# A change to a kernel

A Trainium2 kernel in raw Bass. Each change is traced through the code before it is run; then its result is given, and at the end why.

## The inputs

From the reference program:

~~~python
D_MODEL = 1024
BATCH = 1
SEQ = 256
DEPTH = 1
HG_HEADS = 8
HG_KEY_DIM = 128
HG_VAL_DIM = D_MODEL // HG_HEADS
HG_KEY = HG_HEADS * HG_KEY_DIM
HG_VAL = HG_HEADS * HG_VAL_DIM
HG_CHUNK = 64
SG_GROUPS = 8
SG_GROUP_DIM = 64
SG_WIDTH = SG_GROUPS * SG_GROUP_DIM
SG_CHUNK = 128
FFN_HIDDEN = ((8 * D_MODEL // 3 + 255) // 256) * 256
PLE_DIM = 256
EPS = 1e-6
IN_SPLITS = (HG_KEY, HG_KEY, HG_KEY, HG_VAL, HG_VAL, SG_WIDTH, SG_WIDTH, D_MODEL, D_MODEL)
N_IN = HG_KEY * 3 + HG_VAL * 2 + SG_WIDTH * 2 + D_MODEL * 2
DEPTH_2 = 2
N_MIXERS = 2
FOURIER_GROUPS = 4
FOURIER_GROUP_DIM = D_MODEL // FOURIER_GROUPS
RET_HEADS = 4
RET_QK_DIM = D_MODEL // RET_HEADS
RET_V_DIM = 2 * RET_QK_DIM
RET_CHUNK = 128
ROPE_BASE = 10000.0
D_FF = -(-8 * D_MODEL // (3 * 256)) * 256
_drawn_inputs = setup_inputs
def setup_inputs(seed=0):
    out = dict(first_inputs(seed))
    for name, value in second_inputs(seed + 1).items():
        if name != "x":
            out[name + "_2"] = value
    return out
def setup_inputs(seed=0):
    import zlib
    import numpy as np
    out = dict(_drawn_inputs(seed))
    spreads = {}
    factors = {'sg_b': 2.684,
     'sg_ln_b': 5.742,
     'b_ada_2': 6.359,
     'norm_mix_g_2': 8.0,
     'norm_ffn_g_2': 8.0,
     'final_norm_g_2': 2.824,
     'b_ada_final_2': 4.281}
    for name, (base, spread) in spreads.items():
        noise = np.random.default_rng([zlib.crc32(name.encode()), seed]).standard_normal(out[name].shape)
        drawn = base * np.exp(spread * noise) if base else spread * noise
        out[name] = __import__('jax').numpy.asarray(drawn.astype(out[name].dtype))
    for name, factor in factors.items():
        out[name] = (out[name] * factor).astype(out[name].dtype)
    return out
~~~

## The kernel

This version passes the check below. Parts that the changes do not touch are left out, as marked.

~~~python
from contextlib import ExitStack
import concourse.bass as bass
from concourse import mybir
F32 = mybir.dt.float32
F32R = mybir.dt.float32r
U8 = mybir.dt.uint8
ALU = mybir.AluOpType
ACT = mybir.ActivationFunctionType
AX = mybir.AxisListType
P = 128
S = 256
TT = S // P
D = 1024
KT = D // P
# ... lines 15 to 17 left out
HEADS = 8
HH = HEADS // 2
RH = 4
RV = 512
# ... lines 22 to 28 stand in the diff
STAGES = [("zu", 2), ("zv", 2), ("qa", 2), ("fa", 2), ("ba", 2), ("zi", 4), ("zg", 4),
          ("qb", 2), ("fb", 2), ("bb", 2), ("ga", 4), ("gb", 4), ("wb", 2), ("wa", 4),
          ("wout", 4), ("ple", 1), ("ffn0", 2 * GROUPS), ("down0", GROUPS), ("pleg", 4),
          ("fo", 4), ("ffn1", 2 * GROUPS), ("down1", GROUPS), ("rva", 4), ("rq", 4), ("rk", 4), ("rvb", 4),
          ("rg", 8), ("ro", 8), ("ffn2", 2 * GROUPS), ("down2", GROUPS)]
W0 = {}
NW = 0
for _name, _n in STAGES:
    W0[_name] = NW
# ... lines 38 to 40 left out
BANKS = 4
# ... lines 42 to 63 left out
ORDER = stream_order()
# ... lines 65 to 72 left out
def plan_psum():
    use, u = {}, 0
    for name, n in [("zu", 1), ("zv", 1), ("qa", 1), ("fa", 1), ("ba", 1), ("zi", 2), ("zg", 2),
                    ("qb", 1), ("fb", 1), ("bb", 1), ("ga", 2), ("gb", 2), ("wb", 2), ("wa", 2),
                    ("wout", 2), ("ffn0", GROUPS), ("down0", 2), ("pleg", 2),
                    ("fo", 2), ("ffn1", GROUPS), ("down1", 2), ("rva", 2), ("rq", 2), ("rk", 2), ("rvb", 2),
                    ("rg", 4), ("ro", 2), ("ffn2", GROUPS), ("down2", 2)]:
# ... lines 80 to 86 stand in the diff
             ("h0", GROUPS, "split"), ("tx", 4, "split"),
             ("norm2", 2, "norm"), ("dft1", 4, "split"),
             ("norm2b", 2, "norm"), ("rows0", 2, "row_copied"), ("dft1b", 4, "split"),
             ("norm3", 4, "norm"), ("h1", GROUPS, "split"), ("rows1", 2, "row_copied"),
             ("norm4", 4, "norm"), ("sc", 4, "sc_read"), ("rows2", 2, "row_copied"),
             ("av", 8, "av_read"), ("ty", 8, "split"), ("norm5", 4, "norm"),
             ("h2", GROUPS, "split"), ("rows3", 2, "row_copied"), ("rows4", 2, "row_copied"), ("rows5", 2, "row_copied")]
    for name, n, kind in table:
        jobs[name] = k
        for _ in range(n):
# ... lines 97 to 100 left out
            sem = {"norm": ("norm_read", "norm_act")[half], "split": "lo_done"}.get(kind, kind)
# ... lines 102 to 108 left out
USE, JOB, RELEASE, SPLIT = plan_psum()
def tile_job(name, t, half=0):
    if name == "norm0":
        return JOB[name] + 2 * half + t
    return (JOB[name + "b"] if name in ("norm1", "norm2") and t else JOB[name] + 2 * t) + half
PIECES = 4
# ... lines 115 to 117 left out
RQ = {}
NRQ = 0
for _name, _n in [("norm0", 2), ("ln", 2), ("pva", 2), ("pvb", 2), ("mix", 4), ("ffn", 2),
                  ("norm2", 2), ("norm3", 2), ("norm4", 2), ("av", 8), ("norm5", 2), ("norm6", 2)]:
    RQ[_name] = NRQ
# ... lines 123 to 126 left out
def program(nc, stream, x, pT, cols, rows, sg_wT, masks, ident, dft, rot, decay, out):
    with ExitStack() as ctx:
        base = (nc.sbuf_base + 255) // 256 * 256
        def sb(name, kb, shape, dt=F32):
            return nc.alloc_sbuf_tensor_at(name, shape, dt, offset=int(base + kb * 1024))
        raw = sb("raw", 0, [P, RAW, 2048])
        w_hi = sb("w_hi", 24, [P, WS, 2048], F32R)
        w_lo = sb("w_lo", 56, [P, WS, 2048], F32R)
        ht = [sb("ht_hi", 96, [P, KT, S], F32R), sb("ht_lo", 104, [P, KT, S], F32R)]
        gt = [sb("gt_hi", 112, [P, FT, S], F32R), sb("gt_lo", 134, [P, FT, S], F32R)]
        xres = sb("xres", 156, [P, TT, D])
        xn = sb("xn", 164, [P, TT, D])
        idn = sb("idn", 172, [P, P])
        ones_r = sb("ones", 172.5, [P, P], F32R)
        ones = ones_r[:].bitcast(F32)
# ... lines 142 to 144 left out
        lbt = sb("lbt", 174.75, [P, 5, 16])
        expo = sb("expo", 175.125, [P, 4])
        st = sb("st", 175.25, [P, NRQ, 3, 4])
        bn = sb("bn", 177, [P, 2, 6])
# ... lines 149 to 154 stand in the diff
        zg = sb("zg", 185.25, [P, TT, D])
        hgrow = sb("hgrow", 201.25, [P, 2, 512])
        msk = sb("msk", 205.25, [P, 8, P], U8)
        sgw = sb("sgw", 185.25, [P, HEADS, P])
        vg = sb("vg", 189.25, [P, TT, 512])
        lnrow = sb("lnrow", 193.25, [P, 2, 512])
        qf = sb("qf", 112, [P, HH, S])
# ... lines 162 to 200 left out
        pair = [ctx.enter_context(nc.psum_tensor(f"pair{i}", [P, 2, 512], F32)) for i in range(2)]
        tp = [ctx.enter_context(nc.psum_tensor(f"tp{i}", [P, 512], F32)) for i in range(BANKS)]
        warm = tp[BANKS - 1]
        sems = {}
        def sem(name):
            if name not in sems:
                sems[name] = ctx.enter_context(nc.semaphore(name))
# ... lines 208 to 214 stand in the diff
        half_ready = sem("half_ready")
        evac = [sem("evac0"), sem("evac1")]
        tp_done = sem("tp_done")
        t_hi = sem("t_hi")
        lo_done = sem("lo_done")
        norm_read = sem("norm_read")
        norm_act = sem("norm_act")
        crow_in = sem("crow_in")
        ss_done = sem("ss_done")
        ms_done = sem("ms_done")
        rstd_done = sem("rstd_done")
        xn_done = sem("xn_done")
        x_ready = sem("x_ready")
        x_in = [sem("x_in0"), sem("x_in1")]
# ... lines 229 to 273 left out
        def colv(name, i, n=1):
            return col[:, COLS[name] + i:COLS[name] + i + n]
        def mixed(gr):
            return pair[(USE["fo"] + gr // 2) % 2][:, gr % 2, :]
        def at_least(eng, s, value):
            if value > 0:
                eng.wait_ge(s, value)
# ... lines 281 to 296 stand in the diff
            for n, (t, a, b) in enumerate([(0, 0, D)] + [(1, a, b) for a, b in LAST]):
                sp.wait_ge(out_ready, n + 1)
                sp.dma_start(out[t, :, a:b], outb[:, t, a:b]).then_inc(out_done, 16)
            sp.wait_ge(out_done, 64)
        @block.gpsimd
        def _(pool):
# ... lines 303 to 306 left out
            def rsqrt(q, n=1, w=1):
                for r in range(q, q + n):
                    pool.wait_ge(ms_done, r + 1)
                    g.tensor_tensor(st[:, r, 2, 0:w], st[:, r, 1, 0:w], expo[:, 0:w], ALU.pow).then_inc(rstd_done, 1)
# ... lines 311 to 313 left out
            pool.dma_start(lnrow[:, 0, :], rows[0:1, 0:512].to_broadcast([P, 512])).then_inc(sgu_in, 16)
            pool.dma_start(lnrow[:, 1, :], rows[0:1, 512:1024].to_broadcast([P, 512])).then_inc(sgu_in, 16)
            pool.wait_ge(hi_done, pieces_done(5))
            pool.dma_start(crow[:], rows[4:5, :].to_broadcast([P, D])).then_inc(crow_in, 16)
            pool.dma_start(hgrow[:].rearrange("p a b -> p (a b)"), rows[1:2, :].to_broadcast([P, D])).then_inc(hg_in, 16)
# ... lines 319 to 322 left out
            pool.wait_ge(tp_done, JOB["ta"] + 4)
            pool.dma_start(prow[:].rearrange("p a b -> p (a b)"),
                           rows[2:4, :].rearrange("(o a) b -> o (a b)", o=1).to_broadcast([P, 2 * D])).then_inc(prow_in, 16)
            for t in range(TT):
                pool.wait_ge(tp_done, JOB["tm"] + 2 * t + 2)
                pool.dma_start(xres[:, t, :], x[:, t, :]).then_inc(x_again[t], 16)
# ... lines 329 to 336 left out
            pool.wait_ge(tp_done, JOB["rows1"] + 2)
# ... lines 338 to 344 left out
        def _(pe):
            def passes(a, b):
                return [(a[1], b[0]), (a[0], b[0]), (a[0], b[1])]
            wsp = (w_hi, w_lo)
            def wait_chunk(w):
                pe.wait_ge(raw_done, pieces_done(AT_RAW["w", w]))
            def claim_pair(use):
                if use >= 2:
                    wait_evac(pe, use - 2)
            def claim(k):
# ... lines 355 to 361 stand in the diff
                                       b[:, w % WS, k * 512:(k + 1) * 512],
                                       start=(c == 0 and k == 0 and n == 0), stop=(c == 1 and k == 3 and n == 2))
                if t == TT - 1:
                    mm.then_inc(w_used, 1)
# ... lines 366 to 371 left out
            def wide(w, use):
                for c in range(2):
                    wide_chunk(w + c, use, c)
# ... lines 375 to 385 left out
            def turned_head(w, use, norm, split):
                for c in range(4):
                    wait_chunk(w + c)
                    if c < 2:
                        wait_split(split, c + 1)
                    if c % 2 == 0:
                        claim_pair(use + c // 2)
                    wide_part(w + c, use + c // 2, c % 2, 0)
                    if c == 2:
                        norm()
                for c in range(4):
                    if c < 2:
                        wait_split(split, 3 + c)
                    wide_part(w + c, use + c // 2, c % 2, 1)
# ... lines 400 to 422 left out
            def outer_by_pieces(w, n, use, src, before, after):
                def part(c, t, a0, b0, dst, first=0):
# ... lines 425 to 466 left out
            def turn(k, srcs):
                claim(k)
                for n, a in enumerate(srcs):
                    mm = pe.transpose(tp[k % BANKS][:, n * P:(n + 1) * P], a, idn[:])
                mm.then_inc(tp_done, 1)
            def turn_tile(name, src, t, ready, n):
                def go():
                    pe.wait_ge(ready, n)
                    for half in range(2):
                        turn(tile_job(name, t) + half,
                             [src[:, t, (4 * half + k) * P:(4 * half + k + 1) * P] for k in range(4)])
                return go
# ... lines 479 to 493 left out
            def ffn(name, jobs, norm, split):
                turned_head(W0[name], USE[name], norm, split)
                hidden(name, jobs, 0)
                for j in range(FIRST, GROUPS):
                    wide(W0[name] + 2 * j, USE[name] + j)
                    hidden(name, jobs, j - 1)
            def down(name, jobs, after, last=False):
# ... lines 501 to 503 left out
                after = {(0, 1): lambda: hidden(name.replace("down", "ffn"), jobs, GROUPS - 1), **after}
# ... lines 505 to 523 left out
            def levels(half, name):
                job = JOB["pa" if half == 0 else "pb"]
                for lv in range(8):
# ... lines 527 to 530 left out
                    for s in range(2):
# ... lines 532 to 536 left out
                        mm.then_inc(tp_done, 1)
            def across(half):
# ... lines 539 to 541 left out
                for s in range(2):
# ... lines 543 to 548 left out
                    mm.then_inc(tp_done, 1)
            def values(half):
                pe.wait_ge(sem("p_copied"), 16 * half + 16)
                pe.wait_ge(sem("off_copied"), 2 * half + 2)
                for t in range(TT):
                    k = JOB["pva" if half == 0 else "pvb"] + t
                    claim(k)
                    for hd in range(HH):
                        for s in range(2):
                            mm = pe.matmul(tp[k % BANKS][:, hd * P:(hd + 1) * P], at[:, s, hd, t * P:(t + 1) * P],
                                           vv[:, s, (HH * half + hd) * P:(HH * half + hd + 1) * P],
                                           start=(s == 0), stop=(s == 1))
                    mm.then_inc(tp_done, 1)
# ... lines 562 to 570 stand in the diff
                    piece = PIECES * c + k + 1
                    if t == 0:
                        pe.wait_ge(hi_done, piece)
                    if k == 0:
# ... lines 575 to 587 stand in the diff
                    mm.then_inc(w_used, 1)
            def keep_warm(n):
# ... lines 590 to 605 stand in the diff
                    if name == "ba" and c == 0:
                        pe.wait_ge(ln_done, 2)
                        pe.wait_ge(sgu_in, 48)
                        for t in range(TT):
                            k = JOB["sgu"] + t
# ... lines 611 to 614 left out
                            mm.then_inc(tp_done, 1)
# ... lines 616 to 630 left out
            outer(W0["wb"], 2, USE["wb"], lambda part, k, t: bt[part][:, t, k * P:(k + 1) * P],
                  after={(0, 0): lambda: across(1), (1, 0): lambda: values(1),
                         (0, 1): turn_tile("ta", zg, 0, a_out, 3)})
            outer(W0["wa"], 4, USE["wa"], tiles(gt),
                  before={(0, 0): lambda: wait_split("ta", 2), (0, 1): lambda: wait_split("ta", 4)},
                  after={(1, 0): turn_tile("ta", zg, 1, a_out, 4),
                         (0, 1): turn_tile("tm", ga, 0, merged, 1)})
            outer(W0["wout"], 4, USE["wout"], tiles(ht),
                  before={(0, 0): lambda: wait_split("tm", 2), (0, 1): lambda: wait_split("tm", 4)},
                  after={(1, 0): turn_tile("tm", ga, 1, merged, 2),
                         (2, 1): turn_tile("norm1", xn, 0, xn_done, 3)})
            embed()
            ffn("ffn0", "h0", turn_tile("norm1", xn, 1, xn_done, 4), "norm1")
            down("down0", "h0", after={(GROUPS - 2, 1): turn_tile("tx", xres, 0, x_ready, 3)})
            outer(W0["pleg"], 4, USE["pleg"], tiles(ht),
                  before={(0, 0): lambda: wait_split("tx", 2), (0, 1): lambda: wait_split("tx", 4)},
                  after={(2, 0): turn_tile("tx", xres, 1, x_ready, 4),
                         (2, 1): turn_tile("norm2", xn, 0, xn_done, 5)})
            pe.wait_ge(cs_done, 1)
            def features(name, t, normed):
                for gr in range(4):
                    k = JOB[name] + gr
                    if gr % 2 == 0:
                        wait_split(normed, 1 + gr // 2)
                    claim(k)
                    for d in range(2):
                        for n, (a, b) in enumerate(passes(ht, cs)):
                            mm = pe.matmul(tp[k % BANKS][:, 0:2 * HALF].rearrange("p (a b) -> p a b", a=2),
# ... lines 659 to 661 left out
                    mm.then_inc(tp_done, 1)
            def tokens(name, t, groups):
                for gr in groups:
                    wait_split(name, gr + 1)
                    for m in range(2):
                        for part in range(2):
                            for o, (a, b) in enumerate(passes(tt, cs)):
                                mm = pe.matmul(mixed(gr)[:, m * S:(m + 1) * S],
                                               a[:, t, gr, part * HALF + m:part * HALF + m + P],
                                               b[:, t, (2 - m) * part * S:((2 - m) * part + 1) * S],
                                               start=(t == 0 and m == 0 and part == 0 and o == 0),
                                               stop=(t == 1 and m == 1 and part == 1 and o == 2))
                    if t:
                        mm.then_inc(mix_done, 1)
            features("dft1", 0, "norm2")
            wait_evac(pe, USE["pleg"])
            wait_evac(pe, USE["pleg"] + 1)
            tokens("dft1", 0, (0, 1))
            turn_tile("norm2", xn, 1, xn_done, 6)()
            tokens("dft1", 0, (2, 3))
            gate_rows("rows0", 1)
            features("dft1b", 1, "norm2b")
            tokens("dft1b", 1, range(4))
            outer(W0["fo"], 4, USE["fo"], tiles(ht),
                  before={(c, 0): lambda c=c: pe.wait_ge(mix_lo, max(c + 1, 2)) for c in range(4)},
                  after={(1, 1): turn_tile("norm3", xn, 0, xn_done, 7)})
            ffn("ffn1", "h1", turn_tile("norm3", xn, 1, xn_done, 8), "norm3")
            down("down1", "h1", after={(4, 1): lambda: gate_rows("rows1", 2),
                                       (GROUPS - 3, 1): turn_tile("norm4", xn, 0, xn_done, 9)})
            turned_head(W0["rva"], USE["rva"], turn_tile("norm4", xn, 1, xn_done, 10), "norm4")
            for name in ("rq", "rk"):
                for c in range(4):
                    feat(W0[name] + c, USE[name] + c // 2, c % 2)
            for c in range(4):
                wide_chunk(W0["rvb"] + c, USE["rvb"] + c // 2, c % 2)
                if c == 1:
                    pe.wait_ge(rot_done, 4)
                if c:
                    for hd in ((), (0,), (1, 2), (3,))[c]:
# ... lines 701 to 706 left out
                        mm.then_inc(tp_done, 1)
            gate_rows("rows2", 3, dgb)
            def turn_head(hd):
                pe.wait_ge(y_done, hd + 1)
                for t in range(TT):
                    turn(JOB["ty"] + 2 * hd + t, [gg[:, t, (4 * hd + k) * P:(4 * hd + k + 1) * P] for k in range(4)])
            for c in range(8):
                wide_chunk(W0["rg"] + c, USE["rg"] + c // 2, c % 2)
                if c == 0:
                    wait_evac(pe, USE["rvb"])
                    wait_evac(pe, USE["rvb"] + 1)
                    pe.wait_ge(ar_done, RH)
                if c < RH:
                    for t in range(TT):
                        k = JOB["av"] + 2 * c + t
                        claim(k)
                        for s in range(2):
                            for n, (a, b) in enumerate([(ar_lo, vr_hi[:, s, c * RV:(c + 1) * RV]),
                                                        (ar_hi, vr_hi[:, s, c * RV:(c + 1) * RV]), (ar_hi, vr_lo[c][:, s, :])]):
                                mm = pe.matmul(tp[k % BANKS][:], a[:, c, s, t * P:(t + 1) * P], b,
                                               start=(s == 0 and n == 0), stop=(s == 1 and n == 2))
                        mm.then_inc(tp_done, 1)
                elif c > RH:
                    turn_head(c - RH - 1)
            outer(W0["ro"], 8, USE["ro"], tiles(gt),
                  before={(0, 0): lambda: wait_split("ty", 2), (2, 0): lambda: wait_split("ty", 4),
                          (4, 0): lambda: wait_split("ty", 6), (6, 0): lambda: wait_split("ty", 8)},
                  after={(0, 1): lambda: turn_head(RH - 1), (5, 1): turn_tile("norm5", xn, 0, xn_done, 11)})
            ffn("ffn2", "h2", turn_tile("norm5", xn, 1, xn_done, 12), "norm5")
            down("down2", "h2", after={(2, 1): lambda: gate_rows("rows3", 4), (GROUPS - 3, 0): lambda: gate_rows("rows4", 5, dgb),
                                       (GROUPS - 2, 0): lambda: gate_rows("rows5", 6)}, last=True)
        @block.scalar
        def _(act):
            sc = nc.scalar
            act.dma_start(idn[:], ident).then_inc(idn_in, 16)
            act.dma_start(col[:], cols).then_inc(col_in, 16)
            def split_hi(w):
# ... lines 744 to 749 left out
                sc.activation(w_hi[:, w % WS, :], raw[:, n % RAW, :], ACT.Copy).then_inc(hi_done, 1)
# ... lines 751 to 754 left out
            def evacuate(dst, use, func, scale=1.0, last=True):
                ins = sc.activation(dst, pair[use % 2][:], func, scale=scale)
                if last:
                    ins.then_inc(evac[use % 2], 1)
            def hi(k, dst, src=None):
                if src is None:
                    at_least(act, tp_done, k + 1)
                    src = tp[k % BANKS][:]
                sc.activation(dst, src, ACT.Copy).then_inc(t_hi, 1)
            def norm_squares(q, t, n_x):
                act.wait_ge(x_ready, n_x) if n_x else act.wait_ge(x_in[t], 16)
                sc.activation(xn[:, t, :], xres[:, t, :], ACT.Square, accum_out=st[:, q, 0, 0:1]).then_inc(ss_done, 1)
            def norm_scaled(name, t, scale, shift, dst, half=1):
                k = tile_job(name, t, half)
                act.wait_ge(tp_done, k + 1)
                if k in SPLIT:
                    at_least(act, lo_done, SPLIT[k] - 1)
                for m in range(4):
                    f = 4 * half + m
                    ins = sc.activation(dst[:, m * P:(m + 1) * P], tp[k % BANKS][:, m * P:(m + 1) * P], ACT.Identity,
                                        scale=scale[:, f:f + 1], bias=0.0 if shift is None else shift[:, f:f + 1])
                ins.then_inc(sem(RELEASE[k][0]), 1)
            def norm_hi(name, t, half):
                k = tile_job(name, t, half)
                act.wait_ge(sem(RELEASE[k][0]), RELEASE[k][1])
                hi(k, ht[0][:, 4 * half:4 * half + 4, t * P:(t + 1) * P],
                   hb[:, k % 2, :].rearrange("p (k s) -> p k s", k=4))
# ... lines 782 to 785 left out
            def post_squares(q, t, w, use, halves):
# ... lines 787 to 790 left out
                sc.activation(xn[:, t, :].rearrange("p (a b) -> p a b", a=2), pair[(use + t) % 2][:], ACT.Square,
                              accum_out=st[:, q, 0, 0:1]).then_inc(ss_done, 1)
# ... lines 793 to 816 left out
            def across(half):
                for s in range(2):
# ... lines 819 to 822 left out
                    sc.activation(at[:, s, :, (1 - s) * P:(2 - s) * P], tp[k % BANKS][:].rearrange("p (a b) -> p a b", a=HH),
                                  ACT.Copy).then_inc(sem("off_copied"), 1)
            def value_squares(half):
                for t in range(TT):
                    k = JOB["pva" if half == 0 else "pvb"] + t
                    act.wait_ge(tp_done, k + 1)
                    if half:
                        act.wait_ge(a_out, 2)
                    sc.activation(osq[:, t, :], tp[k % BANKS][:], ACT.Square).then_inc(pv_sq, 1)
# ... lines 832 to 834 left out
            def ffn(name, jobs):
                w, use = W0[name], USE[name]
                for j in range(GROUPS):
                    pair_ready(w + 2 * j + 1)
                    if j >= 2:
                        act.wait_ge(tp_done, JOB[jobs] + j - 1)
                    sc.activation(prod[:, j % 2, :, :], pair[(use + j) % 2][:, :, 0:256], ACT.Silu).then_inc(silu_done, 1)
                    if j:
                        hidden_his(jobs, j - 1)
                    tick(w + 2 * j)
                    tick(w + 2 * j + 1)
            def _two(a, k):
                act.wait_ge(tp_done, k + 1)
                return a.rearrange("p (a b) -> p a b", a=2)
            def gate_rows(name, row):
                for half in range(2):
                    k = JOB[name] + half
# ... lines 852 to 887 stand in the diff
                tick(W0[q])
                if half:
                    act.wait_ge(tp_done, JOB["offa"] + 2)
# ... lines 891 to 893 left out
                sc.activation(qf[:], pair[USE[q] % 2][:].rearrange(as4, b=2), ACT.Silu).then_inc(evac[USE[q] % 2], 1)
                if half == 0:
                    act.wait_ge(crow_in, 16)
                    sc.activation(crow[:], crow[:], ACT.Silu).then_inc(ca_done, 1)
# ... lines 898 to 904 left out
                sc.activation(kf[:], pair[USE[f] % 2][:].rearrange(as4, b=2), ACT.Sigmoid, scale=-1.0).then_inc(evac[USE[f] % 2], 1)
# ... lines 906 to 912 left out
                sc.activation(kb[:], pair[USE[b] % 2][:].rearrange(as4, b=2), ACT.Sigmoid, scale=-1.0).then_inc(evac[USE[b] % 2], 1)
# ... lines 914 to 925 left out
            def gated_chunks(half, name0, plan):
                for lv in range(8):
                    w = W0[name0] + lv
                    if lv % 2 == 1:
                        pair_ready(w)
                        dst, func = plan[lv // 2]
# ... lines 932 to 967 left out
                norm_scaled("norm1", 0, colv("ffn_pre", 0, 8), None, hb[:, tile_job("norm1", 0, half) % 2, :], half)
# ... lines 969 to 1085 left out
            for n, (a, b) in enumerate(LAST):
                act.wait_ge(x_ready, 14 + n)
                sc.activation(xn[:, 1, a:b], xres[:, 1, a:b], ACT.Square,
                              accum_out=st[:, RQ["norm6"] + 1, 0, n:n + 1]).then_inc(ss_done, 1)
        @block.vector
        def _(dve):
# ... lines 1092 to 1097 left out
            def as_f32(a):
                return a.bitcast(F32)
            whi32 = as_f32(w_hi[:])
            ht32, gt32, tt32 = as_f32(ht[0][:]), as_f32(gt[0][:]), as_f32(tt[0][:])
# ... lines 1102 to 1108 left out
            def ada(a):
                n = AT_RAW["a", a]
                wait_landed(dve, n)
                for half in range(2):
                    src = raw[:, n % RAW, half * D:(half + 1) * D]
                    ins = v.scalar_tensor_tensor(out=src, in0=src, scalar=1.0, in1=crow[:], op0=ALU.mult, op1=ALU.mult,
                                                 accum_out=mod[:, 2 * a + half:2 * a + half + 1])
# ... lines 1116 to 1120 left out
            def ready(use, t, w, halves):
# ... lines 1122 to 1125 left out
            def mean(q):
                dve.wait_ge(ss_done, SS[q])
                v.tensor_scalar(st[:, q, 1, 0:1], st[:, q, 0, 0:1], 1.0 / D, EPS, ALU.mult, ALU.add).then_inc(ms_done, 1)
            def mean_square(q):
                mean(q)
                dve.wait_ge(rstd_done, q + 1)
            def two(a):
                return a.rearrange("p (a b) -> p a b", a=2)
            def norm(q, t, before=None):
# ... lines 1135 to 1138 left out
            def scaled(name, t, scale, shift, dst, half=0):
                k = tile_job(name, t, half)
                dve.wait_ge(tp_done, k + 1)
                if k in SPLIT:
                    at_least(dve, lo_done, SPLIT[k] - 1)
                for m in range(4):
                    f = 4 * half + m
                    ins = v.tensor_scalar(dst[:, m * P:(m + 1) * P], tp[k % BANKS][:, m * P:(m + 1) * P],
                                          scale[:, f:f + 1], None if shift is None else shift[:, f:f + 1],
                                          ALU.mult, *(() if shift is None else (ALU.add,)))
                ins.then_inc(sem(RELEASE[k][0]), 1)
            def norm_lo(name, t, half):
                k = tile_job(name, t, half)
                dve.wait_ge(t_hi, SPLIT[k] + 1)
                where = (slice(None), slice(4 * half, 4 * half + 4), slice(t * P, (t + 1) * P))
                v.tensor_tensor(ht[1][where], hb[:, k % 2, :].rearrange("p (k s) -> p k s", k=4), ht32[where],
                                ALU.subtract).then_inc(lo_done, 1)
# ... lines 1156 to 1166 left out
            def turned(k, dst, hi32, q, t):
                where = (slice(None), slice(4 * q, 4 * q + 4), slice(t * P, (t + 1) * P))
# ... lines 1169 to 1193 left out
            def gate_diagonals(gate, read=None, dg=dg):
# ... lines 1195 to 1200 left out
                for part in range(2):
                    ins = v.tensor_tensor(dg[part][:], idn[:].unsqueeze(1).to_broadcast([P, KT, P]),
# ... lines 1203 to 1207 left out
            def ffn(name, jobs):
                w, use = W0[name], USE[name]
                for j in range(GROUPS):
                    dve.wait_ge(silu_done, GROUPS * int(name[-1]) + j + 1)
                    v.tensor_tensor(prod[:, j % 2, :, :], prod[:, j % 2, :, :], pair[(use + j) % 2][:, :, 256:512],
                                    ALU.mult).then_inc(evac[(use + j) % 2], 1)
                    if j:
                        hidden_los(jobs, j - 1)
                    if j >= ADA_FIRST:
                        ada(ADA_AT[w + 2 * j - 1])
                    tick(w + 2 * j)
                    tick(w + 2 * j + 1)
            def head_gates(half, read_banks):
                q, f, b = ("qa", "fa", "ba") if half == 0 else ("qb", "fb", "bb")
                def keys(d, name, kx):
                    wait_evac(dve, USE[name])
                    for hd in range(HH):
                        n = 8 * d + HH * half + hd
                        ins = v.tensor_scalar(kx[:, hd, :], kx[:, hd, :], lbt[:, 0, n:n + 1], None, ALU.mult)
                    return ins
                def gates(d, fx):
                    for hd in range(HH):
                        n = 8 * d + HH * half + hd
                        ins = v.tensor_scalar(fx[:, hd, :], fx[:, hd, :], lbt[:, 0, n:n + 1], lbt[:, 4, n:n + 1],
# ... lines 1232 to 1275 left out
            def take_scores(half, lv):
                for s in range(2):
                    k = JOB["pa" if half == 0 else "pb"] + 2 * lv + s
                    dve.wait_ge(tp_done, k + 1)
                    n = RELEASE[k][1]
                    if n > 2:
                        dve.wait_ge(sem("p_copied"), n - 2)
                    v.copy_predicated(at[:, s, :, s * P:(s + 1) * P], msk[:, lv:lv + 1, :].to_broadcast([P, HH, P]),
                                      tp[k % BANKS][:].rearrange("p (a b) -> p a b", a=HH)).then_inc(sem("p_copied"), 1)
            def head_squares(half, t):
# ... lines 1286 to 1288 left out
                v.tensor_scalar(st[:, q, 1, :], st[:, q, 0, :], 1.0 / P, EPS, ALU.mult, ALU.add).then_inc(ms_done, 1)
            def head_outputs(half, t):
                q = RQ["pva" if half == 0 else "pvb"] + t
                k = JOB["pva" if half == 0 else "pvb"] + t
                dve.wait_ge(rstd_done, q + 1)
                at_least(dve, a_out, 2 * half)
                v.tensor_tensor(on[:, t, :].rearrange("p (a b) -> p a b", a=HH),
                                tp[k % BANKS][:].rearrange("p (a b) -> p a b", a=HH),
                                st[:, q, 2, :].unsqueeze(2).to_broadcast([P, HH, P]), ALU.mult).then_inc(sem("pv_read"), 1)
                dve.wait_ge(zg_done, half + 1)
                dve.wait_ge(sem("pv_read"), 2 * half + t + 1)
                z = zg[:, t, half * 512:(half + 1) * 512]
                v.tensor_tensor(z, z, on[:, t, :], ALU.mult).then_inc(a_out, 1)
            def lo_piece(w, q):
# ... lines 1303 to 1338 stand in the diff
            link(v.reciprocal(lbt[:, 2, :], lbt[:, 1, :]))
            link(v.tensor_tensor(lbt[:, 3, :], lbt[:, 1, :], lbt[:, 2, :], ALU.mult))
            link(v.tensor_tensor(lbt[:, 4, :], lbt[:, 3, :], lbt[:, 3, :], ALU.subtract))
# ... lines 1342 to 1344 left out
            wait_evac(dve, USE["zv"])
            dve.wait_ge(sgu_in, 48)
            for t in range(TT):
# ... lines 1348 to 1350 left out
                v.tensor_scalar(st[:, q, 1, 0:1], mv[:, t, 1:2], EPS, None, ALU.add).then_inc(ms_done, 1)
                dve.wait_ge(rstd_done, q + 1)
                link(v.tensor_scalar(vg[:, t, :], vg[:, t, :], mv[:, t, 0:1], st[:, q, 2, 0:1], ALU.subtract, ALU.mult))
                link(v.tensor_tensor(vg[:, t, :], vg[:, t, :], lnrow[:, 0, :], ALU.mult))
                v.tensor_tensor(vg[:, t, :], vg[:, t, :], lnrow[:, 1, :], ALU.add).then_inc(ln_done, 1)
                tick(3 + t)
            tick(5)
            def gate_positions():
                for t in range(TT):
                    k = JOB["sgu"] + t
                    dve.wait_ge(tp_done, k + 1)
                    v.tensor_tensor(vg[:, t, :].rearrange("p (a b) -> p a b", a=8), tp[k % BANKS][:].rearrange("p (a b) -> p a b", a=8),
                                    colv("sg_b", 0, 8).unsqueeze(2).to_broadcast([P, 8, 64]), ALU.add).then_inc(sem("sgu_read"), 1)
            def gate_u():
                for t in range(TT):
                    dve.wait_ge(sem("sgu_read"), t + 1)
# ... lines 1367 to 1540 left out
            for n, name in enumerate(("rq", "rk")):
                dst = qr if n == 0 else kr
# ... lines 1543 to 1578 left out
            def gated_head(hd):
                dve.wait_ge(sem("av_read"), 2 * hd + 2)
                wait_evac(dve, USE["rg"] + hd)
                for t in range(TT):
                    z = gg[:, t, hd * RV:(hd + 1) * RV]
                    ins = v.tensor_tensor(z, z, yr[t][:, hd * RV:(hd + 1) * RV], ALU.mult)
# ... lines 1585 to 1649 left out
            for n, (a, b) in enumerate(LAST):
# ... lines 1651 to 1660 left out
                else:
                    c = 0 if final else n + 1
                    ins = v.scalar_tensor_tensor(out=st[:, q, 1, c:c + 1], in0=st[:, q, 0, n:n + 1], scalar=1.0 / D,
# ... lines 1664 to 1673 left out
def kernel(**inputs):
# ... lines 1675 to 1712 left out
    for half, h in enumerate("ab"):
# ... lines 1714 to 1718 left out
    stream = np.stack([(weights if kind == "w" else adas)[n] for kind, n in ORDER])
    def columns(a):
        return a.reshape(-1, P).T
    table = np.concatenate([columns(get(n).reshape(-1)) for n in (
# ... lines 1723 to 1762 left out
~~~

## The check

Each version is built for the chip and then run in the instruction-level simulator with its race detector on. The run must end, and the outputs must be finite and agree with the reference within bounds. A version can fail by a data race, a semaphore race, a deadlock, NaN or inf, wrong values, a read of memory that it has not written, or a refusal by the build. The simulator fills memory that was never written with NaN and refuses most reads of bytes that still belong to an earlier tile.

## Change 1, to the kernel above

~~~diff
--- before.py
+++ after.py
@@ -22,7 +22,7 @@
 EPS = 1e-6
 LAST = ((0, 512), (512, 768), (768, 1024))
 TINY = 1.1754943508222875e-38
-WARM = 16
+WARM = 11
 RAW = 3
 WS = 4
 GROUPS = FT // 2
@@ -80,7 +80,7 @@
         use[name] = u
         u += n
     jobs, release, split, counts, splits, k = {}, [], {}, {}, 0, 0
-    table = [("norm0", 4, "norm"), ("sgu", 2, "sgu_read"), ("pa", 16, "p_copied"),
+    table = [("norm0", 4, "norm"), ("rstd", 1, "rows_read"), ("sgu", 2, "sgu_read"), ("pa", 16, "p_copied"),
              ("offa", 2, "off_copied"), ("pva", 2, "pv_read"), ("tb", 2, "split"), ("pb", 16, "p_copied"),
              ("offb", 2, "off_copied"), ("pvb", 2, "pv_read"), ("ta", 4, "split"),
              ("tm", 4, "split"), ("norm1", 2, "norm"), ("ple", 4, "ple_read"), ("norm1b", 2, "norm"),
@@ -149,6 +149,9 @@
         mv = sb("mv", 177.125, [P, 2, 2])
         crow = sb("crow", 177.25, [P, D])
         hb = sb("hb", 181.25, [P, 2, 512])
+        hx = [sb("hx_hi", 112, [P, KT, S], F32R), sb("hx_lo", 120, [P, KT, S], F32R)]
+        xg = sb("xg", 128, [P, KT, S])
+        rr = sb("rr", 136, [P, TT, P])
         ga = sb("ga", 156, [P, TT, D])
         gb = sb("gb", 193.25, [P, TT, D])
         vv = sb("vv", 164, [P, TT, D])
@@ -208,7 +211,10 @@
             return sems[name]
         landed = [sem(f"landed{i}") for i in range(RAW)]
         first_in = [sem(f"first_in{q}") for q in range(PIECES)]
-        xn_half = sem("xn_half")
+        next_in = [sem(f"next_in{q}") for q in range(PIECES)]
+        rr_done = sem("rr_done")
+        hn_hi = sem("hn_hi")
+        hn_done = sem("hn_done")
         raw_done = sem("raw_done")
         hi_done = sem("hi_done")
         w_used = sem("w_used")
@@ -281,16 +287,21 @@
         def wait_evac(eng, use):
             eng.wait_ge(evac[use % 2], use // 2 + 1)
         def wait_landed(eng, n):
-            eng.wait_ge(landed[n % RAW], 16 * (n // RAW + (n % RAW > 0)))
+            eng.wait_ge(landed[n % RAW], 16 * (n // RAW + (n % RAW > 1)))
         block = ctx.enter_context(nc.Block())
         @block.sync
         def _(sp):
+            def piece(n, q, sem):
+                part = slice(q * 512, (q + 1) * 512)
+                sp.dma_start(raw[:, n, part], stream[n][:, part]).then_inc(sem[q], 16)
             sp.dma_start(xres[:, 0, :], x[:, 0, :]).then_inc(x_in[0], 16)
+            piece(0, 0, first_in)
             sp.dma_start(xres[:, 1, :], x[:, 1, :]).then_inc(x_in[1], 16)
+            for q in range(1, PIECES):
+                piece(0, q, first_in)
             for q in range(PIECES):
-                sp.dma_start(raw[:, 0, q * 512:(q + 1) * 512], stream[0][:, q * 512:(q + 1) * 512]).then_inc(first_in[q], 16)
-            for n in range(1, RAW):
-                sp.dma_start(raw[:, n, :], stream[n]).then_inc(landed[n], 16)
+                piece(1, q, next_in)
+            sp.dma_start(raw[:, 2, :], stream[2]).then_inc(landed[2], 16)
             for n in range(RAW, NRAW):
                 sp.wait_ge(raw_done, pieces_done(n - RAW))
                 sp.dma_start(raw[:, n % RAW, :], stream[n]).then_inc(landed[n % RAW], 16)
@@ -355,7 +366,7 @@
                 if k >= BANKS:
                     name, value = RELEASE[k - BANKS]
                     pe.wait_ge(sem(name), value)
-            def wide_part(w, use, c, t):
+            def wide_part(w, use, c, t, ht=ht):
                 for k in range(4):
                     for n, (a, b) in enumerate(passes(ht, wsp)):
                         mm = pe.matmul(pair[use % 2][:, t, :], a[:, 4 * c + k, t * P:(t + 1) * P],
@@ -562,9 +573,9 @@
             pe.wait_ge(consts, 1)
             for n in range(WARM):
                 pe.matmul(warm[:, 384:512], ones[:], ones[:], start=(n == 0), stop=(n == WARM - 1))
-            def first_tile(t, half, ready, n):
-                pe.wait_ge(ready, n)
-                turn(tile_job("norm0", t, half), [xn[:, t, (4 * half + k) * P:(4 * half + k + 1) * P] for k in range(4)])
+            def first_tile(t, half):
+                pe.wait_ge(x_in[t], 16)
+                turn(tile_job("norm0", t, half), [xres[:, t, (4 * half + k) * P:(4 * half + k + 1) * P] for k in range(4)])
             def first_part(c, t, after={}):
                 n = SPLIT[tile_job("norm0", t, c)] + 1
                 for k in range(4):
@@ -575,13 +586,13 @@
                         pe.wait_ge(t_hi, n)
                     out = pair[USE["zu"] % 2][:, t, :]
                     ki, tk, wk = 4 * c + k, slice(t * P, (t + 1) * P), slice(k * 512, (k + 1) * 512)
-                    pe.matmul(out, ht[0][:, ki, tk], w_hi[:, c, wk], start=(c == 0 and k == 0), stop=False)
+                    pe.matmul(out, hx[0][:, ki, tk], w_hi[:, c, wk], start=(c == 0 and k == 0), stop=False)
                     if t == 0:
                         pe.wait_ge(raw_done, piece)
-                    pe.matmul(out, ht[0][:, ki, tk], w_lo[:, c, wk], start=False, stop=False)
+                    pe.matmul(out, hx[0][:, ki, tk], w_lo[:, c, wk], start=False, stop=False)
                     if k == 0:
                         pe.wait_ge(lo_done, n)
-                    mm = pe.matmul(out, ht[1][:, ki, tk], w_hi[:, c, wk], start=False, stop=(c == 1 and k == 3))
+                    mm = pe.matmul(out, hx[1][:, ki, tk], w_hi[:, c, wk], start=False, stop=(c == 1 and k == 3))
                     if k in after:
                         after[k]()
                 if t == TT - 1:
@@ -590,16 +601,24 @@
                 for _ in range(n):
                     pe.matmul(warm[:, 384:512], ones[:], ones[:], start=True, stop=True)
             def next_halves():
-                first_tile(1, 0, xn_half, 2)
-                first_tile(0, 1, xn_done, 1)
+                first_tile(1, 0)
+                first_tile(0, 1)
+            def raw_wide(w, use):
+                for c in range(2):
+                    wait_chunk(w + c)
+                    for t in range(TT):
+                        wide_part(w + c, use, c, t, hx)
             pe.wait_ge(idn_in, 16)
-            first_tile(0, 0, xn_half, 1)
+            first_tile(0, 0)
             keep_warm(8)
             first_part(0, 0, after={0: next_halves})
-            first_part(0, 1, after={1: lambda: first_tile(1, 1, xn_done, 2)})
+            first_part(0, 1, after={1: lambda: first_tile(1, 1)})
             first_part(1, 0)
             first_part(1, 1)
-            wide(W0["zv"], USE["zv"])
+            pe.wait_ge(rr_done, 1)
+            turn(JOB["rstd"], [rr[:, t, :] for t in range(TT)])
+            raw_wide(W0["zv"], USE["zv"])
+            pe.wait_ge(hn_done, 1)
             for name in ("qa", "fa", "ba"):
                 for c in range(2):
                     feat(W0[name] + c, USE[name], c)
@@ -852,36 +871,53 @@
                     act.wait_ge(tp_done, k + 1)
                     sc.activation(row[:, half * 512:(half + 1) * 512], tp[k % BANKS][:], ACT.Copy).then_inc(sem("row_copied"), 1)
             def hi_piece(w, q):
-                act.wait_ge(first_in[q], 16) if w == 0 else wait_landed(act, w)
+                act.wait_ge((first_in, next_in)[w][q], 16)
                 sc.activation(w_hi[:, w, q * 512:(q + 1) * 512], raw[:, w, q * 512:(q + 1) * 512],
                               ACT.Copy).then_inc(hi_done, 1)
             def first_scaled(half):
+                k = tile_job("norm0", 1, half)
+                act.wait_ge(tp_done, k + 1)
                 act.wait_ge(col_in, 16)
-                norm_scaled("norm0", 1, colv("mix_pre", 0, 8), None, hb[:, tile_job("norm0", 1, half) % 2, :], half)
+                for m in range(4):
+                    f = 4 * half + m
+                    ins = sc.activation(xg[:, f, P:2 * P], tp[k % BANKS][:, m * P:(m + 1) * P], ACT.Identity,
+                                        scale=colv("mix_pre", f), bias=0.0)
+                ins.then_inc(sem(RELEASE[k][0]), 1)
+            def raw_hi(t, half):
+                k = tile_job("norm0", t, half)
+                act.wait_ge(sem(RELEASE[k][0]), RELEASE[k][1])
+                where = (slice(None), slice(4 * half, 4 * half + 4), slice(t * P, (t + 1) * P))
+                hi(k, hx[0][where], xg[where])
+            def scaled_gelu(dst, use):
+                act.wait_ge(rstd_done, RQ["norm0"] + 2)
+                for t in range(TT):
+                    ins = sc.activation(dst[:, t, :], pair[use % 2][:, t, :], ACT.Gelu, scale=st[:, RQ["norm0"] + t, 2, 0:1])
+                ins.then_inc(evac[use % 2], 1)
             norm_squares(RQ["norm0"], 0, 0)
-            norm_squares(RQ["norm0"] + 1, 1, 0)
             hi_piece(0, 0)
-            norm_hi("norm0", 0, 0)
+            raw_hi(0, 0)
             for q in range(1, PIECES):
                 hi_piece(0, q)
             first_scaled(0)
-            norm_hi("norm0", 1, 0)
+            raw_hi(1, 0)
+            raw_hi(0, 1)
             for q in range(PIECES):
                 hi_piece(1, q)
-            norm_hi("norm0", 0, 1)
             first_scaled(1)
-            norm_hi("norm0", 1, 1)
+            raw_hi(1, 1)
             for w in range(2, WS):
                 split_hi(w)
+            act.wait_ge(sem("rows_read"), 1)
+            sc.activation(ht[0][:], xg[:], ACT.Copy).then_inc(hn_hi, 1)
             act.wait_ge(lb_e, 1)
             sc.activation(lbt[:, 1, :], lbt[:, 0, :], ACT.Exp).then_inc(lb_e, 1)
             tick(0)
             pair_ready(1)
-            evacuate(u[:], USE["zu"], ACT.Gelu)
+            scaled_gelu(u, USE["zu"])
             tick(1)
             tick(2)
             pair_ready(3)
-            evacuate(vg[:], USE["zv"], ACT.Gelu)
+            scaled_gelu(vg, USE["zv"])
             tick(3)
             def head_gates(half):
                 q, f, b = ("qa", "fa", "ba") if half == 0 else ("qb", "fb", "bb")
@@ -1303,36 +1339,51 @@
                 part = slice(q * 512, (q + 1) * 512)
                 dve.wait_ge(hi_done, PIECES * w + q + 1)
                 v.tensor_tensor(w_lo[:, w, part], raw[:, w, part], whi32[:, w, part], ALU.subtract).then_inc(raw_done, 1)
-            def first_norm(t, half, done):
-                part = slice(half * 512, (half + 1) * 512)
-                v.tensor_scalar(xn[:, t, part], xres[:, t, part], st[:, RQ["norm0"] + t, 2, 0:1], None,
-                                ALU.mult).then_inc(done, 1)
+            hx32 = as_f32(hx[0][:])
             def first_scaled(half):
                 k = tile_job("norm0", 0, half)
-                scaled("norm0", 0, colv("mix_pre", 0, 8), None, hb[:, k % 2, :], half)
-                dve.wait_ge(norm_read, RELEASE[k][1])
-            mean_square(RQ["norm0"])
-            first_norm(0, 0, xn_half)
-            first_norm(0, 1, xn_done)
+                dve.wait_ge(tp_done, k + 1)
+                for m in range(4):
+                    f = 4 * half + m
+                    ins = v.tensor_scalar(xg[:, f, 0:P], tp[k % BANKS][:, m * P:(m + 1) * P], colv("mix_pre", f), None, ALU.mult)
+                ins.then_inc(sem(RELEASE[k][0]), 1)
+            def raw_lo(t, half):
+                k = tile_job("norm0", t, half)
+                dve.wait_ge(t_hi, SPLIT[k] + 1)
+                where = (slice(None), slice(4 * half, 4 * half + 4), slice(t * P, (t + 1) * P))
+                v.tensor_tensor(hx[1][where], xg[where], hx32[where], ALU.subtract).then_inc(lo_done, 1)
+            q = RQ["norm0"]
             dve.wait_ge(col_in, 16)
             first_scaled(0)
-            mean(RQ["norm0"] + 1)
             lo_piece(0, 0)
-            dve.wait_ge(rstd_done, RQ["norm0"] + 2)
-            first_norm(1, 0, xn_half)
-            norm_lo("norm0", 0, 0)
-            for q in range(1, PIECES):
-                lo_piece(0, q)
-            first_norm(1, 1, xn_done)
-            norm_lo("norm0", 1, 0)
+            raw_lo(0, 0)
+            mean(q)
+            lo_piece(0, 1)
             first_scaled(1)
+            lo_piece(0, 2)
+            lo_piece(0, 3)
+            raw_lo(1, 0)
+            dve.wait_ge(x_in[1], 16)
+            v.scalar_tensor_tensor(out=xn[:, 1, :], in0=xres[:, 1, :], scalar=1.0, in1=xres[:, 1, :], op0=ALU.mult, op1=ALU.mult,
+                                   accum_out=st[:, q + 1, 0, 0:1]).then_inc(ss_done, 1)
             lo_piece(1, 0)
-            norm_lo("norm0", 0, 1)
-            for q in range(1, PIECES):
-                lo_piece(1, q)
-            norm_lo("norm0", 1, 1)
+            raw_lo(0, 1)
+            mean(q + 1)
+            for p in range(1, PIECES):
+                lo_piece(1, p)
+            raw_lo(1, 1)
+            dve.wait_ge(rstd_done, q + 2)
+            for t in range(TT):
+                ins = v.tensor_scalar(rr[:, t, :], ones[:], st[:, q + t, 2, 0:1], None, ALU.mult)
+            ins.then_inc(rr_done, 1)
             split_lo(2)
+            k = JOB["rstd"]
+            dve.wait_ge(tp_done, k + 1)
+            v.tensor_tensor(xg[:], xg[:], tp[k % BANKS][:, 0:S].unsqueeze(1).to_broadcast([P, KT, S]),
+                            ALU.mult).then_inc(sem("rows_read"), 1)
             split_lo(3)
+            dve.wait_ge(hn_hi, 1)
+            v.tensor_tensor(ht[1][:], xg[:], ht32[:], ALU.subtract).then_inc(hn_done, 1)
             gamma = colv("gamma", 0, 16)
             v.tensor_tensor(lbt[:, 0, :], gamma, gamma, ALU.subtract).then_inc(lb_e, 1)
             dve.wait_ge(lb_e, 2)
~~~

### Trace

1. Hunks in order.
- `WARM` 16 to 11.
- Job table gains `("rstd", 1, "rows_read")` after norm0; every later job index moves up by 1, and its bank with it.
- New SBUF: `hx_hi` 112–120 KiB, `hx_lo` 120–128, `xg` 128–136, `rr` 136–137, over `gt`, `qf` and unseen buffers.
- `xn_half` removed; `next_in`, `rr_done`, `hn_hi`, `hn_done` added.
- `wait_landed` uses `n % RAW > 1`.
- SP loads chunk 1 in four pieces on `next_in`.
- `wide_part` takes an `ht` argument.
- `first_tile` transposes `xres`, waiting on `x_in[t]`.
- `first_part` reads `hx`.
- PE: `rstd` transpose of `rr`, `raw_wide`, wait on `hn_done`.
- ACT: `hi_piece`, `first_scaled` into `xg`, `raw_hi`, `scaled_gelu`, copy into `ht[0]`; second `norm_squares` removed.
- DVE: `first_scaled`, `raw_lo`, squares of tile 1, `rr`, `xg` rescale, `ht[1]`; `first_norm` removed.

2. `wait_landed`. Slots 0 and 1 now get their first increment at n=3 and n=4: formula 16·(1+0)=16 for both. Slot 2: n=2 gives 16·(0+1)=16, n=5 gives 32, n=7 (slot 1) gives 32. All match. `hi_piece` waits on one semaphore per piece, each with one DMA. `lo_piece(1,p)` reads `raw` after `hi_done >= 4+p+1`, which follows `next_in[p]`.

3. Jobs and banks. norm0 is k=0..3 with `2*half+t`: (0,0)=0, (1,0)=1, (0,1)=2, (1,1)=3, banks 0..3. `rstd` is k=4, bank 0; `claim(4)` waits on `RELEASE[0]`, the DVE read of bank 0. `sgu` is k=5,6, claiming the readers of jobs 1,2. Job 8 (bank 0) waits `rows_read >= 1`, posted by the DVE multiply that reads bank 0. `keep_warm` writes bank 3 before job 3 in PE order; the PSUM page of the Trainium skill states that matmuls start and complete in program order. The parity buffer `hb[:, k % 2]` is guarded by `lo_done >= SPLIT[k]-1`, and within each `"norm"` entry of the job table the jobs remain consecutive. The line choosing `half` for the release semaphore (97–100) is left out; the new code takes the name from `RELEASE[k][0]` on both sides.

4. Removed `first_norm` and the `xn_done` count. The removed lines include:
`first_norm(0, 1, xn_done)` and `first_norm(1, 1, xn_done)`, each ending in `.then_inc(done, 1)`.
Before the change, norm0 therefore posted `xn_done` 1 and 2, consumed by `first_tile(0, 1, xn_done, 1)` and `first_tile(1, 1, xn_done, 2)`. No added line increments `xn_done`. Do later waits depend on those two counts? The PE lines outside the diff keep absolute thresholds:
`turn_tile("norm1", xn, 0, xn_done, 3)`, `("norm1", xn, 1, xn_done, 4)`, norm2 at 5 and 6, norm3 at 7 and 8, norm4 at 9 and 10, norm5 at 11 and 12.
The pattern is two per norm, starting from norm0's two. In the passing version norm1 tile 0 brings the count to 3 and tile 1 to 4. The body of `norm` (1135–1138) is left out, but the diff does not touch it, so each call still posts what it posted: one.

5. Running the count after the change. norm1 tile 0 posts `xn_done` = 1, norm1 tile 1 posts 2. PE, inside `outer(W0["wout"], ...)` at the `after` key (2,1), executes `pe.wait_ge(xn_done, 3)`. Can a third increment arrive without PE moving? The next poster is norm2 tile 0. Its input is the residual after `ffn0`, `down0` and `pleg`, all PE work that stands later in PE's program than this wait. Even the increment for norm1 tile 1 needs the `wout` matmuls of tile 1; whether `outer` has issued them by (2,1) is in unseen lines, and either way the count stops at 2 at most. On the other side, ACT's `norm_scaled("norm1", 0, ...)` waits `tp_done >= k+1` for the very transpose behind the blocked wait, and the DVE lo step for it waits on `t_hi` from ACT. The DVE cannot reach norm2. PE waits on `xn_done >= 3`, which needs PE: a cycle on every schedule. Even counting the whole program, norm1 to norm5 supply 10 increments against a final wait for 12.

6. Does anything fail before that point? The new `xg` chain.
- DVE `first_scaled(half)` writes `xg[:, f, 0:P]` after `tp_done >= k+1`; ACT `raw_hi(0, half)` waits the release of k. ACT's own write for t=1 is followed by `act.wait_ge(sem(RELEASE[k][0]), ...)` before its read.
- `raw_lo` waits `t_hi >= SPLIT[k]+1`; ACT's `hi` order is k=0,1,2,3 as `raw_hi(0,0)`, `(1,0)`, `(0,1)`, `(1,1)`, and `lo_done` follows the same order on DVE, so counts 1..4 match `first_part`'s `n`.
- In-place `xg` multiply: ACT's last read of `xg` is covered by `t_hi >= 4` in `raw_lo(1,1)`. DVE's own reads in `raw_lo(1,1)` are covered through PE, which waits `lo_done >= 4` in `first_part(1,1)` before the `rstd` transpose that `tp_done >= 5` awaits.
- ACT copy to `ht[0]` waits `rows_read`; DVE `ht[1]` waits `hn_hi`; PE waits `hn_done`.

7. Early ordering for deadlock. DVE `first_scaled(1)` needs `tp_done >= 3`; `next_halves` runs after k=0 of `first_part(0,0)`, which needs `hi_done` 1, `t_hi` 1, `raw_done` 1 and `lo_done` 1, all posted earlier in DVE and ACT order. `mean(q)` needs ACT's first squares, ACT's first instruction after `x_in[0]`. ACT `first_scaled(1)` needs `tp_done >= 4`, issued after k=1 of `first_part(0,1)`, needing `lo_done` 2 from `raw_lo(1,0)`, which needs ACT's `raw_hi(1,0)`, earlier than that. PE `rr_done` comes after `rstd_done >= 2` from Pool, fed by `mean(q+1)`. ACT `split_hi(2)`, `(3)` precede the `rows_read` wait and need only landed chunks. This opening completes.

8. `ss_done` now has two posters. Could `mean(q)` be met by the DVE increment? That increment stands after `mean(q)`'s wait in DVE's program, so value 1 can only be ACT's; value 2 is then DVE's, and `mean(q+1)` waits for it before reading `st[:, q+1, 0]`. The new `scalar_tensor_tensor` has the form of `ada`: SBUF fp32 inputs from partition 0, `accum_out` in SBUF.

9. Overlap of `qf` (112 KiB) with `hx_hi`. ACT writes `qf` after the `qa` matmuls, which follow `raw_wide` and the `hn_done` wait on PE, so the `hx` and `xg` reads are finished, given the pair wait in lines 891–893, which are left out. Other buffers at 112–137 KiB are declared in lines 162–200, also left out.

10. Values. `rr[:, t, :]` holds rstd of token p across all columns; its transpose puts token rstd along columns t·128..t·128+127 of bank 0, broadcast over `KT`. `scaled_gelu` applies rstd per token partition to the unnormalised product, which is linear in x. Both are consistent; `ones` is read by DVE long after PE's `consts` wait has been passed and relayed via `tp_done`.

11. Weighing. The opening phase closes; the unseen overlaps at 112–137 KiB leave a small chance of an earlier race. The certain fault is the two lost `xn_done` increments: PE should stall at `pe.wait_ge(xn_done, 3)` for norm1 tile 0 during `wout`, with ACT and DVE waiting on its transposes. Forecast: deadlock.

Verdict before the run: it deadlocks (chance of passing: 3 in 100).

### Result

The version deadlocked.

~~~text
DeadlockException: Deadlock detected!
simulate(): machine quiescent with 11 timeline(s) still parked — deadlock:
  Core 0: PE waits for DVE, DVE waits for ACT, ACT waits for PE.
  Core 0: PE is stuck at I-2457 (EventSemaphore, just before kernel.py:481): xn_done (Sem129) is 1 and must be >= 3. DVE I-8771 (TensorScalarPtr, kernel.py:1486) would add 1, but comes 9 instructions after I-8754, where DVE is stuck; 8 more instructions would add to it.
  Core 0: DVE is stuck at I-8754 (TensorTensor, kernel.py:1190): t_hi (Sem121) is 14 and must be >= 15. ACT I-7315 (Activation, kernel.py:782) would add 1, but comes 5 instructions after I-7309, where ACT is stuck; 72 more instructions would add to it.
  Core 0: ACT is stuck at I-7309 (EventSemaphore, just before kernel.py:793): tp_done (Sem120) is 57 and must be >= 58. PE I-2461 (Matmult, kernel.py:481) would add 1, but comes 4 instructions after I-2457, where PE is stuck; 100 more instructions would add to it.
  Core 0: PL is stuck at I-669 (TensorTensor, kernel.py:321): ms_done (Sem127) is 10 and must 
~~~

## Trying a fix

Steps 4 and 5 found it: PE is stuck with `xn_done` at 1, needing 3. DVE's `rr` writes must supply the two lost increments, with PE's `rr_done` wait moved to `xn_done`; this keeps every later threshold, including any in left-out lines.

~~~diff
--- before.py
+++ after.py
@@ -213,5 +213,4 @@
         first_in = [sem(f"first_in{q}") for q in range(PIECES)]
         next_in = [sem(f"next_in{q}") for q in range(PIECES)]
-        rr_done = sem("rr_done")
         hn_hi = sem("hn_hi")
         hn_done = sem("hn_done")
@@ -616,5 +615,5 @@
             first_part(1, 0)
             first_part(1, 1)
-            pe.wait_ge(rr_done, 1)
+            pe.wait_ge(xn_done, 2)
             turn(JOB["rstd"], [rr[:, t, :] for t in range(TT)])
             raw_wide(W0["zv"], USE["zv"])
@@ -1375,6 +1374,5 @@
             dve.wait_ge(rstd_done, q + 2)
             for t in range(TT):
-                ins = v.tensor_scalar(rr[:, t, :], ones[:], st[:, q + t, 2, 0:1], None, ALU.mult)
-            ins.then_inc(rr_done, 1)
+                v.tensor_scalar(rr[:, t, :], ones[:], st[:, q + t, 2, 0:1], None, ALU.mult).then_inc(xn_done, 1)
             split_lo(2)
             k = JOB["rstd"]
~~~

The two `rr` writes bring `xn_done` to 2 before PE transposes `rr`, so norm1 posts 3 and 4 and norm5 ends at 12. The third increment needs PE's later work, so no early count can satisfy the wait for 2. What remains open is a fault that the stall hid: the bank shift of every later job, or a left-out buffer over 112 to 137 KiB. The run got as far as `tp_done` 57, so passing is likely. Chance of passing: 83 in 100.

The patched version passed the check.

The run confirms that two restored `xn_done` posts cure the stall; the patched version was not run on a chip. Order is unchanged: PE still waits for both `rr` writes. The patch gives up `rr_done`, a semaphore of the change. "DVE's `rr` writes must supply" is too strong: lowering PE's ten printed thresholds, 3 to 12, by 2 is another place to mend (any wait on `xn_done` in left-out lines would have to be lowered too). The one run tested the hunks together.

## Why change 1 failed

The deciding rule comes from the code: a wait for at least a count is met only if increments that add up to that count can come without any work that stands behind the wait. Before the change, `first_norm` posted the first two for norm0, so norm1 tile 0's post was the third. A chip would hang too (not run): the cycle holds on every schedule, and the Trainium skill's "Debugging Trainium Hangs" lists unsatisfiable semaphore waits as a cause of hangs.

The trace in hindsight. Step 4 decided it by listing the increments removed with `first_norm`; step 5 followed them to PE's wait for 3. One detail of step 4 is off: it places the remaining posts in the body of `norm` (1135–1138), but the message puts the next post, I-8771, at kernel.py:1486, which is line 1435 before the change, in the left-out lines 1367 to 1540.

Steps 4 and 5 rested on left-out lines, assuming one post per tile of norm1 to norm5; the message confirms the total, 1+1+8 = 10. Step 5 left open whether the count stops at 1 or 2: it stops at 1, since DVE blocks on `t_hi` before I-8771.

Steps 3 and 9 also rested on left-out lines (release semaphore choice, pair wait, buffers at 112–137 KiB). The patched version keeps those buffers and the shifted job table, and the simulator found no fault there; that settles nothing for the chip.

To carry over. When a change removes or adds increments of a counted semaphore, list every remaining wait on that semaphore, including those outside the diff, and recount each absolute threshold: too few posts can leave the wait unmet, and extra ones can let it pass early.
